# A change to a kernel

A Trainium2 kernel in raw Bass. Each change is traced through the code before it is run; then its result is given, and at the end why.

## The inputs

From the reference program:

~~~python
D_MODEL = 1024
BATCH = 1
SEQ = 256
DEPTH = 2
GRID_W = 64
CTX_LEN = 256
N_HEADS = 16
HEAD_DIM = D_MODEL // N_HEADS
NA_ROWS = 8
NA_COLS = 16
CONV_WIDTH = 3
FFN_HIDDEN = -(-8 * D_MODEL // (3 * 256)) * 256
EPS = 1e-6
NEG_INF = -1e30
DEPTH_2 = 1
N_ATTN_HEADS = 8
ATTN_HEAD_DIM = 64
KV_LATENT = 256
N_IDX_HEADS = 8
IDX_HEAD_DIM = 32
TOPK_MAX = 256
Q_BLOCK = 128
N_RWKV_HEADS = 8
RWKV_HEAD_DIM = 64
DECAY_LORA = 64
AAA_LORA = 64
GATE_LORA = 160
N_GROUPS = 4
EXPERTS_PER_GROUP = 8
N_EXPERTS = N_GROUPS * EXPERTS_PER_GROUP
D_EXPERT = 512
TOP_K_EXPERTS = 2
NORM_EPS = 1e-6
GN_EPS = 64e-5
ATTN_W = N_ATTN_HEADS * ATTN_HEAD_DIM
RWKV_W = N_RWKV_HEADS * RWKV_HEAD_DIM
IDX_Q_W = N_IDX_HEADS * IDX_HEAD_DIM
SHIFT_W = 3 * RWKV_W + DECAY_LORA + AAA_LORA + GATE_LORA
IN_SPLITS = (ATTN_W, KV_LATENT, IDX_Q_W, IDX_HEAD_DIM, N_IDX_HEADS, SHIFT_W, D_MODEL, D_MODEL)
IN_W = ATTN_W + KV_LATENT + IDX_Q_W + IDX_HEAD_DIM + N_IDX_HEADS + SHIFT_W + 2 * D_MODEL
def setup_inputs(seed=0):
    out = dict(first_inputs(seed))
    for name, value in second_inputs(seed + 1).items():
        if name != "x":
            out[name + "_2"] = value
    return out
def setup_inputs(seed=0):
    import zlib
    import numpy as np
    out = dict(_drawn_inputs(seed))
    spreads = {}
    factors = {'attn_q_norm': 8.0,
     'attn_k_norm': 8.0,
     'attn_rpb': 60.301,
     'mix_norm_g_2': 4.759,
     'kv_norm_g_2': 64.0,
     'q_norm_g_2': 64.0,
     'k_norm_g_2': 64.0,
     'rwkv_w2_2': 52.704,
     'rwkv_a0_2': 8.0,
     'rwkv_a2_2': 3.239,
     'rwkv_k_k_2': 64.0,
     'rwkv_k_a_2': 8.0,
     'rwkv_r_k_2': 2.752,
     'rwkv_ln_w_2': 64.0,
     'rwkv_ln_b_2': 64.0,
     'moe_norm_g_2': 22.905,
     'router_expert_bias_2': 64.0,
     'rwkv_w0_2': 8.0}
    for name, (base, spread) in spreads.items():
        noise = np.random.default_rng([zlib.crc32(name.encode()), seed]).standard_normal(out[name].shape)
        drawn = base * np.exp(spread * noise) if base else spread * noise
        out[name] = __import__('jax').numpy.asarray(drawn.astype(out[name].dtype))
    for name, factor in factors.items():
        out[name] = (out[name] * factor).astype(out[name].dtype)
    return out
~~~

## The kernel

This version passes the check below. Parts that the changes do not touch are left out, as marked.

~~~python
from contextlib import ExitStack
import numpy as np
import concourse.bass as bass
from concourse import mybir
F32 = mybir.dt.float32
ALU = mybir.AluOpType
ACT = mybir.ActivationFunctionType
AX = mybir.AxisListType
P = 128
D = 1024
KD = D // P
SEQ = 256
FH = 2816
KF = FH // P
# ... lines 15 to 18 left out
HEADS1 = 16
HEADS2 = 8
# ... lines 21 to 26 left out
EG = P // CAP
NGR = NE // EG
# ... lines 29 to 31 left out
RING = 24576
GRP = 512
NG = 6 * D // GRP
PE_G = 4
PARTS = 4
PG_BASE = [0, NG - PE_G, 2 * NG - PE_G, 3 * NG - PE_G]
STREAM = [
# ... lines 39 to 41 left out
    ("fin0", 22, 2048, 4, 3),
    ("fout0", 8, 2816, 4, 2),
# ... lines 44 to 50 stand in the diff
    ("lora", 1, 1536, 1, 1),
    ("branch", 4, 2048, 4, 2),
# ... lines 53 to 60 left out
NA_TOTAL = {"s": HEADS1, "max": 2 * HEADS1, "exp": 2 * HEADS1, "p": 2 * HEADS1, "pv": HEADS1, "o": HEADS1 // 2,
            "tr": 2 * HEADS1 + 10, "pt": 2 * HEADS1 + 10}
LANDED = {"conv": 4, "fin0": 4, "lora": 8, "wout": 6}
FOLD_H, FOLD_W = 5632, 9728
# ... lines 65 to 70 stand in the diff
def count_products():
    before, total = {}, 0
    for name, n, _, _, signals in STREAM:
        if name not in ("qkv", "kvup", "gsig"):
# ... lines 75 to 77 left out
def plan_stream():
    plan, owners, count, shared = {}, [], [0] * 11, {}
    for name, n, size, ring, _ in STREAM:
# ... lines 81 to 87 left out
        plan[name] = dict(n=n, size=size, ring=ring, first=first, base=list(count))
        for s in range(min(n, ring)):
            last = max(i for i in range(n) if i % ring == s)
            a, b = o0 + s * size, o0 + (s + 1) * size
            owners = [o for o in owners if not (a <= o[0] and o[1] <= b)]
            owners.append((a, b, len(plan) * 1000 + last, name, last))
            shared[s + d] = owners[-1]
            count[s + d] += 16 * (last // ring + 1)
        if name == "fin0":
            owners.append((FOLD_H, FOLD_W + 4096, len(plan) * 1000 + n - 1, name, n - 1))
        if name == "fout0":
# ... lines 99 to 104 stand in the diff
            owners.append((GATE_STORE, RING, len(plan) * 1000, name, 0))
    plan["end"] = list(count)
    return plan
VECS = [
    ("cs", 24), ("b_ada", 144), ("g_norm", 48), ("conv_w", 24), ("qk1", 2), ("qk2", 2), ("g_lat", 2),
    ("mu", 15), ("w0", 4), ("a0", 4), ("k_k", 4), ("k_a", 4), ("r_k", 4), ("ln_w", 4), ("ln_b", 4),
# ... lines 111 to 125 left out
def build(nc, xin, ada, cond, vecs, consts, colmask, dist, reset, rpb, rank_c, W, out):
    plan = plan_stream()
    MMB = count_products()
    with ExitStack() as ctx:
# ... lines 130 to 132 left out
        def sem(name):
            if name not in sems:
                sems[name] = ctx.enter_context(nc.semaphore(name))
            return sems[name]
        ring = sb("ring", RING)
        X = sb("X", 4096)
        A = sb("A", 20480)
# ... lines 140 to 150 left out
        PS = ctx.enter_context(nc.psum_tensor("PS", [P, 8, 512], F32))
# ... lines 152 to 159 left out
        def slot(stage, s, a, b, p0=0, p1=P):
            o = OFFSET.get(stage, 0) + plan[stage]["size"] * (s % plan[stage]["ring"])
            return ring[p0:p1, o + a:o + b]
        def slot_landed(eng, stage, s, turn=0):
            r = s % plan[stage]["ring"] + LANDED.get(stage, 0)
            eng.wait_ge(sem(f"landed{r}"), plan[stage]["base"][r] + 16 * (turn + s // plan[stage]["ring"] + 1))
# ... lines 166 to 177 left out
        def mod(layer, chunk, cond):
            o = layer * 96 + chunk * 2 + cond
            return MOD[:, o:o + 1]
        def mod2(layer, c0):
            return MOD[:, layer * 96 + 2 * c0:layer * 96 + 2 * (c0 + 8)].rearrange("p (k c) -> p k c", c=2)
        NORMS = [(0, 0, 2, 0), (24, 0, 2, 0), (0, 1, 2, 0), (24, 1, 1, 0), (0, 2, 1, 1), (24, 2, 1, 1)]
# ... lines 184 to 189 left out
        RB, _r = {}, 0
        for stage, _, _, s2 in RES:
# ... lines 192 to 207 left out
        def ada_steps(n):
            return 2 * PARTS * min(n, PG_BASE[1] + PE_G) + PARTS * max(n - PG_BASE[1] - PE_G, 0)
# ... lines 210 to 214 left out
        HID = A[:, 4096:15360]
# ... lines 216 to 258 left out
        TI, TIT = A[:, 18176:19200], A[:, 19200:20224]
# ... lines 260 to 290 left out
        FS = [ring[:, o:o + 1408].rearrange("p (k m) -> p k m", k=11) for o in FOLD_S]
        FHK = ring[:, 0:4096].rearrange("p (i k t) -> p i k t", i=4, k=4)
        FWK = [ring[:, 4096 + 2048 * b:6144 + 2048 * b].rearrange("p (i k m) -> p i k m", i=4, k=4) for b in range(2)]
        FWV = [ring[:, 8192 + 4096 * q:12288 + 4096 * q].rearrange("p (i k m) -> p i k m", i=4, k=4) for q in range(2)]
        H2 = A[:, 0:2048].rearrange("p (k s t) -> p k s t", k=KD, s=2)
        F1T = A[:, 2048:4096].rearrange("p (i k t) -> p i k t", i=4, k=4)
        F1W = [A[:, 9728:13824].rearrange("p (i k m) -> p i k m", i=4, k=4),
# ... lines 298 to 306 stand in the diff
        TM = SC[:, 0:512]
        MG = XE
# ... lines 309 to 370 left out
        def _(sp):
# ... lines 372 to 381 left out
            def consumed(name, i):
# ... lines 383 to 391 left out
                else:
                    sp.wait_ge(sem("product"), MMB[name] + (sig[name] * (i + 1)))
            for name, n, size, rg, k in STREAM:
                if name == "wout":
                    consumed("gsig", 7)
                for i in range(min(n, rg)):
                    prev = plan[name]["first"][i]
# ... lines 399 to 405 stand in the diff
                    sp.dma_start(V[:, V_LATER:NVEC], vecs[:, V_LATER:NVEC]).then_inc(sem("vecs_in"), 16)
                    sp.dma_start(C[:, C_LATER:NCONST], consts[:, C_LATER:NCONST]).then_inc(sem("consts_in"), 16)
# ... lines 408 to 465 left out
        def _(pool):
            def group_loads(n, parts=range(PARTS)):
                for q in parts:
                    if n:
                        before = ada_steps(n - 1)
                        pool.wait_ge(sem("ada_step"), before + (q + 1) * (ada_steps(n) - before) // PARTS)
                    pool.dma_start(ADA[q], ada[n * PARTS + q]).then_inc(sem(f"ada_in{q}"), 16)
# ... lines 473 to 475 left out
            def fold_conv(i):
                w = slot("conv", i, 0, 2048).rearrange("p (k g m) -> p g k m", k=KD, g=2)
                a11, a12, a21, a22 = w[:, 0, 0:4], w[:, 0, 4:8], w[:, 1, 0:4], w[:, 1, 4:8]
# ... lines 479 to 481 left out
                pool.wait_ge(sem("product"), MMB["ada0"] + 5 if i < 2 else MMB["conv"] + 3 * (i - 1))
                pool.tensor_tensor(f[0], a21, a22, ALU.add).then_inc(sem("cv_sums"), 1)
                pool.wait_ge(sem("cv_sums"), n + 1)
                pool.tensor_tensor(f[1], f[0], a11, ALU.subtract).then_inc(sem("cv_sums"), 1)
                pool.wait_ge(sem("cv_sums"), n + 2)
                pool.tensor_tensor(f[3], a12, f[1], ALU.subtract).then_inc(sem("cv_sums"), 1)
                pool.tensor_tensor(f[2], a11, a21, ALU.subtract).then_inc(sem("cv_sums"), 1)
            for i in range(1, 12):
                fold_conv(i)
                n, half = divmod(i - 1, 2)
# ... lines 492 to 497 left out
            def fold_weights(s):
                w = slot("fin0", s, 0, 2048).rearrange("p (k g m) -> p g k m", k=KD, g=2)
                a11, a12, a21, a22 = w[:, 0, 0:4], w[:, 0, 4:8], w[:, 1, 0:4], w[:, 1, 4:8]
# ... lines 501 to 503 left out
                    pool.wait_ge(sem("product"), MMB["cout"] + 4)
# ... lines 505 to 507 left out
                    pool.wait_ge(sem("product"), MMB["fin0"] + 3 * (s - 1))
                pool.tensor_tensor(f[:, 0], a21, a22, ALU.add).then_inc(sem("pool_made"), 1)
                pool.wait_ge(sem("pool_made"), 4 * s - 3)
                pool.tensor_tensor(f[:, 1], f[:, 0], a11, ALU.subtract).then_inc(sem("pool_made"), 1)
                pool.wait_ge(sem("pool_made"), 4 * s - 2)
                pool.tensor_tensor(f[:, 3], a12, f[:, 1], ALU.subtract).then_inc(sem("pool_made"), 1)
                pool.tensor_tensor(f[:, 2], a11, a21, ALU.subtract).then_inc(sem("pool_made"), 1)
            fold_weights(1)
            fold_weights(2)
            for s in range(3, 22):
                fold_weights(s)
                n, half = divmod(s - 3, 2)
                group_loads(PG_BASE[1] + 1 + n, range(2 * half, 2 * half + 2))
            def fold_out(i, third):
                w0 = slot("fout0", 2 * i, 0, 2816).rearrange("p (k m) -> p k m", k=KF)
                w1 = slot("fout0", 2 * i + 1, 0, 2816).rearrange("p (k m) -> p k m", k=KF)
                a11, a12, a21, a22 = w0[:, 0:11], w0[:, 11:22], w1[:, 0:11], w1[:, 11:22]
                done = MMB["fout0"] + 4 * (i - 1)
                n = 84 + 4 * i
                if third:
                    pool.wait_ge(sem("product"), done + 4 if i else MMB["fin0"] + 3 * 22)
                    pool.tensor_tensor(FS[2], a11, a21, ALU.subtract).then_inc(sem("pool_made"), 1)
# ... lines 530 to 532 left out
                pool.wait_ge(sem("product"), done + 3 if i else MMB["fin0"] + 3 * 20)
                pool.tensor_tensor(FS[0], a21, a22, ALU.add).then_inc(sem("pool_made"), 1)
                pool.wait_ge(sem("pool_made"), n + 1)
                pool.tensor_tensor(FS[1], FS[0], a11, ALU.subtract).then_inc(sem("pool_made"), 1)
                pool.wait_ge(sem("pool_made"), n + 2)
                pool.tensor_tensor(FS[3], a12, FS[1], ALU.subtract).then_inc(sem("pool_made"), 1)
            fold_out(0, False)
            group_loads(PG_BASE[1] + 10, range(2, 4))
            fold_out(0, True)
            group_loads(PG_BASE[1] + 11)
# ... lines 543 to 548 stand in the diff
            pool.wait_ge(sem("rpb_in"), 32)
            pool.wait_ge(sem("folded"), 137)
            pool.tensor_scalar(RPB, RPB, -1.0, None, ALU.mult).then_inc(sem("pool_made"), 1)
            for i, f in enumerate((0, 1, 2, 3, 5)):
                a11, a12, a21, a22, sums = kv_weights(f)
# ... lines 554 to 559 left out
                pool.tensor_tensor(sums[:, 0], a21, a22, ALU.add).then_inc(sem("pool_made"), 1)
                pool.wait_ge(sem("pool_made"), made + 1)
                pool.tensor_tensor(sums[:, 1], sums[:, 0], a11, ALU.subtract).then_inc(sem("pool_made"), 1)
                pool.wait_ge(sem("pool_made"), made + 2)
                pool.tensor_tensor(sums[:, 3], a12, sums[:, 1], ALU.subtract).then_inc(sem("pool_made"), 1)
                pool.tensor_tensor(sums[:, 2], a11, a21, ALU.subtract).then_inc(sem("pool_made"), 1)
                if i == 1:
                    pool.wait_ge(sem("pool_made"), KV0 + 1)
# ... lines 568 to 576 stand in the diff
                n = 3 * (j - 1)
                slot_landed(pool, "fin1", j)
                if j == 2:
                    pool.wait_ge(sem("h_ready"), HB[3] + KD)
                elif j > 2:
                    pool.wait_ge(sem("product"), MMB["fin1"] + 3 * (j - 1))
                pool.tensor_tensor(f[:, 0], a21, a22, ALU.add).then_inc(sem("pool_made"), 1)
                pool.wait_ge(sem("pool_made"), FOLDS + 2 + n + 1)
                pool.tensor_tensor(f[:, 1], f[:, 0], a11, ALU.subtract).then_inc(sem("pool_made"), 1)
                pool.wait_ge(sem("pool_made"), FOLDS + 2 + n + 2)
                pool.tensor_tensor(f[:, 3], a12, f[:, 1], ALU.subtract).then_inc(sem("pool_made"), 1)
            fold_fin1(1)
            fold_fin1(2)
            for j in range(3, 11):
# ... lines 591 to 599 stand in the diff
                pool.tensor_scalar(BIAS1[:, h, :], DIST[:, 1, :], 2.0 ** -(h + 1), None, ALU.mult).then_inc(
                    sem("pool_made"), 1)
# ... lines 602 to 619 left out
            pool.wait_ge(sem("product"), MMB["branch"] + 8)
            pool.dma_start(SC[:, 4032:4160 + CAP], rank_c).then_inc(sem("rank_in"), 16)
        @block.scalar
        def _(act):
# ... lines 624 to 637 left out
            def made_ahead(n, k):
                c0, layer, s2, cond = NORMS[n]
                act.wait_ge(sem("res_done"), RB[RES[n - 1][0]] + k * s2 + 1)
# ... lines 641 to 646 left out
            def norm(n):
                c0, layer, s2, cond = NORMS[n]
# ... lines 649 to 653 left out
                        act.wait_ge(sem("res_done"), RB[RES[n - 1][0]] + (k + 1) * s2)
# ... lines 655 to 663 left out
                    act.wait_ge(sem("product"), MMB["ada0"] + 4)
# ... lines 665 to 683 left out
                act.wait_ge(sem("product"), MMB["fin0"] + 3)
                act.activation(GATE[:, 256:512], PS[:, 0, 256:512], ACT.Silu).then_inc(sem("ffn_act"), 1)
# ... lines 686 to 688 left out
                    act.wait_ge(sem("product"), MMB["fin0"] + 3 * s + 1)
                    act.activation(FIRST, PS[:, 7, (s % 2) * 256:(s % 2) * 256 + 256], ACT.Copy).then_inc(sem("ffn_act"), 1)
                    act.wait_ge(sem("folded"), 4 + 5 * (s - 1) + 3)
                    act.activation(GATE, GATE, ACT.Silu).then_inc(sem("ffn_act"), 1)
# ... lines 693 to 695 left out
                act.wait_ge(sem("product"), MMB["fin1"] + 1)
                act.activation(GATE[:, 256:512], PS[:, 0, 256:512], ACT.Silu).then_inc(sem("ffn_act"), 1)
                def hidden(j):
                    act.wait_ge(sem("tr_att"), 2 * HEADS1 + j)
                    act.activation(HID[:, 512 * j:512 * j + 512], PS[:, 3 * (j % 2) + 1, :], ACT.Copy).then_inc(
                        sem("pt_att"), 1)
                for j in range(1, 11):
                    act.wait_ge(sem("product"), MMB["fin1"] + 3 * j + 1)
                    if j >= 2:
                        act.wait_ge(sem("folded"), F1_BASE + 4 + 5 * (j - 2) + 1)
                    act.activation(FIRST, PS[:, 7, (j % 2) * 256:(j % 2) * 256 + 256], ACT.Copy).then_inc(sem("ffn_act"), 1)
                    if j >= 2:
                        hidden(j - 1)
                    act.wait_ge(sem("folded"), F1_BASE + 4 + 5 * j)
                    act.activation(F1G[:, :, 0, :], F1G[:, :, 0, :], ACT.Silu).then_inc(sem("ffn_act"), 1)
                hidden(10)
            def head_norm(i, bank):
                _, _, T = HN[i]
# ... lines 714 to 718 left out
                    act.wait_ge(sem("folded"), folded_kv((i - 10) // 2, 3 + 2 * (i % 2)))
                elif i < 20:
                    act.wait_ge(sem("product"), MMB["win"] + (i - 16 + 5))
# ... lines 722 to 727 left out
            def head_root(i, stat):
                _, _, T = HN[i]
# ... lines 730 to 737 left out
                    act.wait_ge(sem("tr_att"), NA_TOTAL["tr"] + u + 1)
                    if u >= 4:
                        act.wait_ge(sem("pv_att"), NA_TOTAL["pv"] + u // 2 - 1)
                    act.activation(PT2[u % 4][:, 0:w], PS[:, 4 + u % 2, 0:w], ACT.Copy).then_inc(sem("pt_att"), 1)
# ... lines 742 to 745 left out
                        act.wait_ge(sem("tr_att"), NA_TOTAL["tr"] + u - 3)
# ... lines 747 to 755 left out
                    act.wait_ge(sem("tr_att"), u - 3)
# ... lines 757 to 761 left out
                    act.wait_ge(sem("tr_att"), u + 1)
                    if u >= 4:
                        act.wait_ge(sem("pv_att"), u // 2 - 1)
                    act.activation(p_na(u), PS[:, 4 + u % 2, :], ACT.Copy).then_inc(sem("pt_att"), 1)
# ... lines 766 to 821 left out
            act.wait_ge(sem("product"), MMB["conv"] + 1)
            act.activation(CV[0], PS[:, 0, :], ACT.Copy).then_inc(sem("c_copied"), 1)
            for i in range(1, 12):
                act.wait_ge(sem("product"), MMB["conv"] + 3 * i + 1)
# ... lines 826 to 831 left out
                act.wait_ge(sem("product"), MMB["fout0"] + 4 * i + 1)
                if i:
                    act.wait_ge(sem("folded"), 113 + 5 * (i - 1) + 1)
                act.activation(FIRST, PS[:, 7, (i % 2) * 256:(i % 2) * 256 + 256], ACT.Copy).then_inc(sem("ffn_act"), 1)
            act.wait_ge(sem("ada_step"), ada_steps(PG_BASE[2]))
            for k in range(6):
                made_ahead(2, k)
            act.wait_ge(sem("product"), MMB["fout0"] + 15)
# ... lines 840 to 843 left out
                    act.wait_ge(sem("folded"), folded_kv(f - 1, 1))
                act.activation(FIRST_KV, PS[:, 4, (f % 2) * 256:(f % 2) * 256 + 256], ACT.Copy).then_inc(sem("ffn_act"), 1)
# ... lines 846 to 862 left out
            na_exp(1)
            act.wait_ge(sem("v_mm"), 21)
# ... lines 865 to 870 stand in the diff
            def win_copy(i, bank):
                if i == 0:
# ... lines 873 to 875 left out
                act.wait_ge(sem("product"), MMB["win"] + (i + 1))
                act.activation(WIN[i], PS[:, bank, 0:SEQ], ACT.Copy).then_inc(sem("win_copied"), 1)
# ... lines 878 to 935 left out
                               ACT.Sigmoid, bias=vec("w0", m, m + 1)).then_inc(sem("lora_sig"), 1)
# ... lines 937 to 942 left out
            act.wait_ge(sem("product"), MMB["lora"] + (1))
# ... lines 944 to 996 left out
        def _(pe):
# ... lines 998 to 1009 left out
                mm.then_inc(sem("product"), 1)
# ... lines 1011 to 1016 left out
                mm.then_inc(sem("product"), 1)
# ... lines 1018 to 1078 left out
                mm.then_inc(sem("product"), 2)
# ... lines 1080 to 1084 left out
                    def fold(bank, half, left, right):
                        for k in range(4):
                            mm = pe.matmul(PS[:, bank, half * 256:half * 256 + 256], left[:, k], right[:, k],
                                           start=(k == 0), stop=(k == 3))
                        return mm
# ... lines 1090 to 1094 left out
                    fold(7, i % 2, w[:, 0, 0:4], H4[:, 0:4, 1, :]).then_inc(sem("product"), 1)
                    fold(b + 1, 1, w[:, 0, 4:8], H4[:, 4:8, 1, :])
                    pe.wait_ge(sem("cv_sums"), 4 * i)
# ... lines 1098 to 1100 left out
                    fold(b + 1, 0, f[1], CFH[:, 1]).then_inc(sem("product"), 1)
# ... lines 1102 to 1121 left out
                    def fold(bank, half, left, right):
                        for k in range(4):
                            mm = pe.matmul(PS[:, bank, half * 256:half * 256 + 256], left[:, k], right[:, k],
                                           start=(k == 0), stop=(k == 3))
                        return mm
# ... lines 1127 to 1144 left out
            def fin1_turned(j):
                pe.wait_ge(sem("hid_done"), 24 + j + 1)
                for q in range(4):
                    mm = pe.transpose(PS[:, 3 * (j % 2) + 1, q * P:(q + 1) * P], F1H[j % 2][:, q, :], ident)
                mm.then_inc(sem("tr_att"), 1)
            def ffn_in():
# ... lines 1151 to 1161 left out
                for j in range(1, 11):
                    slot_landed(pe, "fin1", j)
                    a11, a12, a21, a22 = fin1_weights(j)
                    f = F1W[j % 2]
                    b = 3 * (j % 2)
                    def fold(bank, half, tokens, weights):
                        for k in range(4):
                            mm = pe.matmul(PS[:, bank, half * 256:half * 256 + 256], tokens[:, k], weights[:, k],
                                           start=(k == 0), stop=(k == 3))
                        return mm
# ... lines 1172 to 1192 left out
            def ffn_out_folded():
                def fold(bank, half, left, right):
                    for k in range(11):
                        mm = pe.matmul(PS[:, bank, half * 256:half * 256 + 256], left[:, k], right[:, k],
                                       start=(k == 0), stop=(k == 10))
                    return mm
                for i in range(4):
                    slot_landed(pe, "fout0", 2 * i)
                    w0 = slot("fout0", 2 * i, 0, 2816).rearrange("p (k m) -> p k m", k=KF)
                    w1 = slot("fout0", 2 * i + 1, 0, 2816).rearrange("p (k m) -> p k m", k=KF)
# ... lines 1203 to 1214 left out
                    pe.wait_ge(sem("pool_made"), 84 + 4 * i + 4)
# ... lines 1216 to 1221 left out
                    if i < 3:
                        fold(b, 1, w1[:, 11:22], FT[3])
                        fold(b + 2, 0, FS[0], FT[0]).then_inc(sem("product"), 1)
                        fold(b + 2, 1, FS[2], FT[2]).then_inc(sem("product"), 1)
                    else:
                        fold(b + 2, 0, FS[0], FT[0])
                        fold(b + 2, 1, FS[2], FT[2]).then_inc(sem("product"), 1)
# ... lines 1229 to 1247 stand in the diff
                    if m % 4 == 0:
                        slot_landed(pe, stage, m // 4)
                    if m >= 4:
                        pe.wait_ge(sem("res_done"), RB[stage] + (m - 3) * s2)
                    for k in range(KD):
                        if stage == "cout" and m == 0:
# ... lines 1254 to 1563 left out
                def fold(bank, half, weights, tokens):
                    for k in range(4):
                        left, right = (weights[:, k], tokens[:, k]) if f < 3 else (tokens[:, k, o:o + P], weights[:, k])
                        mm = pe.matmul(PS[:, bank, half * 256:half * 256 + 256], left, right, start=(k == 0), stop=(k == 3))
                    return mm
# ... lines 1569 to 1912 left out
        def _(dve):
# ... lines 1914 to 1927 left out
            def ada_group(l, g, half=None):
                conds = (2,) if l == 2 else (0,) if l == 1 and g >= PE_G else (0, 1)
                n = ada_number(l, g)
                dve.wait_ge(sem("cond"), 2 if l < 2 else 3)
                for q in range(PARTS) if half is None else range(2 * half, 2 * half + 2):
                    m = PARTS * g + q
                    dve.wait_ge(sem(f"ada_in{q}"), 16 * (n + 1))
                    for c in conds:
                        done = ada_steps(n) + len(conds) * q
                        if c == 0 and len(conds) == 2 and done:
                            dve.wait_ge(sem("ada_step"), done - 1)
                        dve.tensor_tensor_reduce(out=JUNK if c == 0 and len(conds) == 2 else ADA[q], in0=ADA[q], in1=CR[:, c * D:(c + 1) * D], scale=1.0,
                                                 scalar=vec("b_ada", l * 48 + m, l * 48 + m + 1), op0=ALU.mult, op1=ALU.add,
                                                 accum_out=mod(l, m, min(c, 1))).then_inc(sem("ada_step"), 1)
# ... lines 1942 to 1948 left out
            def ada_ready(l, groups, norms=()):
                dve.wait_ge(sem("ada_step"), ada_steps(ada_number(l, groups)))
                gains(l, norms)
# ... lines 1952 to 1967 left out
            def norm(n):
# ... lines 1969 to 1973 left out
                for s in ((1, 0) if n == 1 else range(s2)):
# ... lines 1975 to 1978 left out
                    for k in range(KD):
                        a = n * 16 + 2 * k + cond + s
                        dve.scalar_tensor_tensor(out=normed(n)[:, k * T + s * SEQ:k * T + (s + 1) * SEQ],
                                                 in0=X[:, s * 2048 + k * SEQ:s * 2048 + (k + 1) * SEQ], scalar=AB[:, a:a + 1],
                                                 in1=PS[:, 7, s * SEQ:(s + 1) * SEQ], op0=ALU.mult,
# ... lines 1984 to 2005 stand in the diff
                dve.wait_ge(sem("folded"), 110)
                dve.tensor_tensor(FT[1], b22, FT[0], ALU.subtract).then_inc(sem("folded"), 1)
                dve.tensor_tensor(FT[2], b22, b12, ALU.subtract).then_inc(sem("folded"), 1)
                dve.wait_ge(sem("folded"), 111)
                dve.tensor_tensor(FT[3], b21, FT[1], ALU.subtract).then_inc(sem("folded"), 1)
                ada_group(1, 10)
                ada_ready(1, 10, (2, 3))
                def two(ap):
                    return ap.rearrange("p (s t) -> p s t", s=2)
                def twice(ap):
                    return ap.unsqueeze(1).to_broadcast([P, 2, SEQ])
                def add_to(m, s, part):
                    xs = X[:, s * 2048 + m * SEQ:s * 2048 + (m + 1) * SEQ]
                    dve.scalar_tensor_tensor(out=xs, in0=part, scalar=mod(0, 40 + m, s), in1=xs, op0=ALU.mult,
                                             op1=ALU.add).then_inc(sem("res_done"), 1)
                for i in range(4):
# ... lines 2022 to 2030 left out
                    dve.tensor_tensor(GATE[:, 0:256], UP[:, 0:256], PS[:, b, 0:256], ALU.add).then_inc(sem("folded"), 1)
                    dve.wait_ge(sem("folded"), n + 3)
                    dve.tensor_tensor(UP[:, 0:256], UP[:, 256:512], PS[:, b + 2, 0:256], ALU.add).then_inc(sem("folded"), 1)
# ... lines 2034 to 2036 left out
                    add_to(2 * i + 1, 0, UP[:, 0:256])
                    dve.wait_ge(sem("product"), MMB["fout0"] + 4 * i + 4)
                    last = PS[:, b, 256:512] if i < 3 else PS[:, 0, 0:256]
                    dve.tensor_tensor(UP[:, 256:512], UP[:, 256:512], last, ALU.add).then_inc(sem("folded"), 1)
                    dve.wait_ge(sem("folded"), n + 5)
                    add_to(2 * i + 1, 1, UP[:, 256:512])
# ... lines 2043 to 2049 stand in the diff
                b11, b12, b21, b22 = H4[:, 0:4, 1, :], H4[:, 0:4, 0, :], H4[:, 4:8, 1, :], H4[:, 4:8, 0, :]
                dve.tensor_tensor(FH4[:, 0], b12, b11, ALU.subtract).then_inc(sem("folded"), 1)
                dve.wait_ge(sem("folded"), 1)
                dve.tensor_tensor(FH4[:, 1], b22, FH4[:, 0], ALU.subtract).then_inc(sem("folded"), 1)
                dve.tensor_tensor(FH4[:, 2], b22, b12, ALU.subtract).then_inc(sem("folded"), 1)
                dve.wait_ge(sem("folded"), 2)
                dve.tensor_tensor(FH4[:, 3], b21, FH4[:, 1], ALU.subtract).then_inc(sem("folded"), 1)
                ada_ready(0, NG)
                dve.wait_ge(sem("u_made"), AHEAD_BASE[2])
                dve.wait_ge(sem("ffn_act"), 1)
                dve.tensor_tensor(HID[:, 0:512], GATE, PS[:, 1, :], ALU.mult).then_inc(sem("hid_done"), 1)
                dve.wait_ge(sem("hid_done"), 3)
                def two(ap):
                    return ap.rearrange("p (s t) -> p s t", s=2)
                def twice(ap):
                    return ap.unsqueeze(1).to_broadcast([P, 2, SEQ])
# ... lines 2066 to 2086 left out
            def ffn_in():
                ahead_out(3, GATE[:, 0:256])
                dve.wait_ge(sem("h_ready"), HB[3] + KD)
                b11, b12, b21, b22 = H2[:, 0:4, 1], H2[:, 0:4, 0], H2[:, 4:8, 1], H2[:, 4:8, 0]
# ... lines 2091 to 2096 left out
                def third(j):
                    a11, _, a21, _ = fin1_weights(j)
                    slot_landed(dve, "fin1", j)
                    dve.tensor_tensor(F1W[j % 2][:, 2], a11, a21, ALU.subtract).then_inc(sem("cv_sums"), 1)
                def two(ap):
                    return ap.rearrange("p (s t) -> p s t", s=2)
                def twice(ap):
                    return ap.unsqueeze(1).to_broadcast([P, 2, SEQ])
# ... lines 2105 to 2319 left out
            def twice(ap):
                return ap.unsqueeze(1).to_broadcast([P, 2, SEQ])
# ... lines 2322 to 2329 left out
            b11, b12, b21, b22 = H4[:, 0:4, 1, :], H4[:, 0:4, 0, :], H4[:, 4:8, 1, :], H4[:, 4:8, 0, :]
# ... lines 2331 to 2343 left out
            for i in range(1, 12):
# ... lines 2345 to 2361 left out
                pair, part = divmod(i, 3)
# ... lines 2363 to 2378 left out
            def kv_posts(f):
                d0, d1 = kv_rows(f)
                b = kv_bank(f)
                def two(ap):
                    return ap.rearrange("p (s t) -> p s t", s=2)
                def twice(ap):
                    return ap.unsqueeze(1).to_broadcast([P, 2, SEQ])
# ... lines 2386 to 2398 left out
            def kv_tokens(second):
                b11, b12, b21, b22 = H4[:, 0:4, 1, :], H4[:, 0:4, 0, :], H4[:, 4:8, 1, :], H4[:, 4:8, 0, :]
# ... lines 2401 to 2421 left out
            kv_posts(5)
            na_attention()
# ... lines 2424 to 2430 stand in the diff
            ahead_out(4, WIN[0])
            dve.wait_ge(sem("dist_in"), 16)
# ... lines 2433 to 2459 left out
            for r in range(TOPK // 8):
# ... lines 2461 to 2466 left out
                for t in range(2):
                    sco = SCO[:, t, 0:keys(t)]
# ... lines 2469 to 2475 stand in the diff
                link(dve.tensor_tensor(sel, sel, NEGM[:, t, 0:keys(t)], ALU.add))
                link(dve.tensor_tensor(BIAS1 if t else BIAS0, BIAS1 if t else BIAS1[:, :, P:2 * P],
                                       sel.unsqueeze(1).to_broadcast([P, HEADS2, keys(t)]), ALU.subtract))
            dsa_attention()
            dve.wait_ge(sem("pv_att"), NA_TOTAL["pv"] + HEADS2)
# ... lines 2481 to 2613 left out
            def two(i):
                return small[:, 2 * i:2 * i + 2]
# ... lines 2616 to 2780 left out
~~~

## The check

Each version is built for the chip and then run in the instruction-level simulator with its race detector on. The run must end, and the outputs must be finite and agree with the reference within bounds. A version can fail by a data race, a semaphore race, a deadlock, NaN or inf, wrong values, a read of memory that it has not written, or a refusal by the build. The simulator fills memory that was never written with NaN and refuses most reads of bytes that still belong to an earlier tile. The race detector takes semaphore waits and drains, with what follows from them, as order. Queue order serves between TensorE's matmuls and transposes, except in the row-tile case below; on another engine it does not order a compute instruction's write after an earlier compute instruction's read, whatever the distance. It also counts as data races, when nothing orders them, two engines on one PSUM bank and 32-partition quadrant, reads included; two matmuls from different row tiles of one tiling mode into one bank and quadrant; and two Pool instructions in which different Q7 cores both read or both write the same 16 partitions, the cores being counted from each operand's start partition. A wait on an engine's compute instruction covers its earlier compute instructions. Most reads of SBUF or PSUM bytes last written under another tensor's name are refused, padding included.

## Change 1, to the kernel above

~~~diff
--- before.py
+++ after.py
@@ -44,7 +44,7 @@
     ("qkv", 6, 4096, 6, 4),
     ("aout", 2, 4096, 6, 4),
     ("fin1", 11, 4096, 4, 3),
-    ("fout1", 8, 2816, 4, 1),
+    ("fout1", 8, 2816, 4, 2),
     ("win", 6, 4096, 6, 4),
     ("kvup", 1, 2048, 1, 1),
     ("gsig", 8, 2048, 8, 1),
@@ -65,6 +65,9 @@
 FOLDS = 4 * 30
 KV0 = 4 * 25
 F1_BASE = 137 + 5 * 7
+FO1_BASE = F1_BASE + 4 + 5 * 10 + 6
+FO1_POOL = FOLDS + 2 + 3 * 10
+EARLY_G = 4
 CONV_S = ((10244, 10756, 11268, 18944), (20480, 20992, 21504, 22016))
 GATE_CUTS = (0, 5, 9, 11, 12, 13, 14, 15, 16)
 FOLD_T, FOLD_S = 11264, (18304, 19712, 16896, 21120)
@@ -99,6 +102,8 @@
             owners.append((FOLD_T, RING - 2048, len(plan) * 1000 + n - 1, name, n - 1))
         if name == "fin1":
             owners.append((16384, 20480, len(plan) * 1000 + n - 1, name, n - 1))
+        if name == "fout1":
+            owners.append((12288, 19328, len(plan) * 1000 + n - 1, name, n - 1))
         if name == "qkv":
             owners.append((0, 16384, len(plan) * 1000 + n - 1, name, n - 1))
         if name == "wout":
@@ -298,9 +303,12 @@
                ring[:, 16384:20480].rearrange("p (i k m) -> p i k m", i=4, k=4)]
         F1H = [A[:, o:o + 512].rearrange("p (q t) -> p q t", q=4) for o in (13824, 14336)]
         F1G = ST3[:, 0:2, :].rearrange("p b (s g t) -> p (b s) g t", s=2, g=2)
-        FOUT1_BANKS = (3, 4, 5, 2)
-        F1_GROUPS = {1: 0, 3: 1, 6: 2, 8: 3}
-        FOUT1_GROUPS = {m: m + 4 for m in range(KD)}
+        F1_GROUPS = {1: 4, 3: 5, 5: 6, 6: 7, 8: 8, 9: 9}
+        HID1 = HID[:, 0:KF * SEQ].rearrange("p (k s t) -> p k s t", k=KF, s=2)
+        FO1T = [o.rearrange("p (k t) -> p k t", k=11) for o in (ring[:, 17920:19328], A[:, 2048:3456])]
+        FO1T += [HID1[:, 0:11, 0, :], X[:, 2048:3456].rearrange("p (k t) -> p k t", k=11)]
+        FO1S = [[t[:, o + 1408 * i:o + 1408 * i + 1408].rearrange("p (k m) -> p k m", k=11) for i in range(4)]
+                for t, o in ((ring, 12288), (A, 9728))]
         FIRST_KV = X[:, 3072:3328]
         GATE, UP, FIRST = ST3[:, 0, :], ST3[:, 1, :], ST3[:, 2, 0:256]
         SG = ring[:, GATE_STORE:RING].rearrange("p (m t) -> p m t", m=KD)
@@ -399,7 +407,7 @@
                     if prev is not None:
                         consumed(*prev)
                     if name in ("qkv", "win") and i == 5:
-                        groups = PG_BASE[2 if name == "qkv" else 3]
+                        groups = PG_BASE[2] + EARLY_G if name == "qkv" else PG_BASE[3]
                         sp.wait_ge(sem("ada_step"), ada_steps(groups))
                     load(name, i)
                 if name == "ada0":
@@ -543,6 +551,8 @@
             for i in range(1, 4):
                 fold_out(i, False)
                 fold_out(i, True)
+                group_loads(PG_BASE[2] + i - 1)
+            group_loads(PG_BASE[2] + 3)
             pool.wait_ge(sem("res_done"), RB["aout"])
             pool.dma_start(RPB, rpb).then_inc(sem("rpb_in"), 16)
             pool.dma_start(CM, colmask).then_inc(sem("rpb_in"), 16)
@@ -568,9 +578,8 @@
                     pool.tensor_tensor(RPB.rearrange("p (r c) -> p r c", c=64), RPB.rearrange("p (r c) -> p r c", c=64),
                                        CM.unsqueeze(1).to_broadcast([P, 96, 64]), ALU.subtract).then_inc(sem("pool_made"), 1)
             pool.wait_ge(sem("exp_att"), 2 * HEADS1)
-            pool.wait_ge(sem("ada_step"), ada_steps(PG_BASE[2]))
             pool.wait_ge(sem("v_mm"), 21)
-            group_loads(PG_BASE[2])
+            group_loads(PG_BASE[2] + EARLY_G)
             def fold_fin1(j):
                 a11, a12, a21, a22 = fin1_weights(j)
                 f = F1W[j % 2]
@@ -591,9 +600,31 @@
                 fold_fin1(j)
                 if j - 2 in F1_GROUPS:
                     group_loads(PG_BASE[2] + F1_GROUPS[j - 2] + 1)
-            for g in range(max(F1_GROUPS.values()) + 2, NG):
-                group_loads(PG_BASE[2] + g)
-            pool.wait_ge(sem("product"), MMB["fout1"] + (8))
+            def fold_fout1(i):
+                w0 = slot("fout1", 2 * i, 0, 2816).rearrange("p (k m) -> p k m", k=KF)
+                w1 = slot("fout1", 2 * i + 1, 0, 2816).rearrange("p (k m) -> p k m", k=KF)
+                a11, a12, a21, a22 = w0[:, 0:11], w0[:, 11:22], w1[:, 0:11], w1[:, 11:22]
+                f = FO1S[i % 2]
+                n = FO1_POOL + 3 * i
+                slot_landed(pool, "fout1", 2 * i)
+                slot_landed(pool, "fout1", 2 * i + 1)
+                if i == 0:
+                    pool.wait_ge(sem("product"), MMB["fin1"] + 3 * 10)
+                elif i == 1:
+                    pool.wait_ge(sem("tr_att"), 2 * HEADS1 + 10)
+                else:
+                    pool.wait_ge(sem("product"), MMB["fout1"] + 4 * (i - 2) + 3)
+                pool.tensor_tensor(f[0], a21, a22, ALU.add).then_inc(sem("pool_made"), 1)
+                pool.wait_ge(sem("pool_made"), n + 1)
+                pool.tensor_tensor(f[1], f[0], a11, ALU.subtract).then_inc(sem("pool_made"), 1)
+                pool.wait_ge(sem("pool_made"), n + 2)
+                pool.tensor_tensor(f[3], a12, f[1], ALU.subtract).then_inc(sem("pool_made"), 1)
+            fold_fout1(0)
+            for i in range(1, 4):
+                if i < 3:
+                    group_loads(PG_BASE[2] + 9 + i)
+                fold_fout1(i)
+            pool.wait_ge(sem("product"), MMB["fout1"] + 16)
             pool.dma_start(DIST.rearrange("p c t -> p (c t)"), dist).then_inc(sem("dist_in"), 16)
             pool.wait_ge(sem("dist_in"), 16)
             for h in range(HEADS2):
@@ -865,6 +896,10 @@
             na_attention()
             norm(3)
             ffn_in()
+            for i in range(4):
+                act.wait_ge(sem("product"), MMB["fout1"] + 4 * i + 1)
+                act.wait_ge(sem("folded"), FO1_BASE + 5 * (i - 1) + 1 if i else F1_BASE + 4 + 5 * 9 + 1)
+                act.activation(FIRST[:, 0:P], PS[:, 7, (i % 2) * 256:(i % 2) * 256 + P], ACT.Copy).then_inc(sem("ffn_act"), 1)
             act.wait_ge(sem("vecs_in"), 32)
             act.wait_ge(sem("consts_in"), 32)
             norm(4)
@@ -1229,19 +1264,55 @@
                         pe.wait_ge(sem("folded"), 113 + 5 * 3)
                         fold(0, 0, w1[:, 11:22], FT[3]).then_inc(sem("product"), 1)
             def ffn_out():
-                pe.wait_ge(sem("pt_att"), 2 * HEADS1 + 9)
-                for m in range(KD):
-                    slot_landed(pe, "fout1", m)
-                    if m >= 4:
-                        pe.wait_ge(sem("res_done"), RB["fout1"] + m - 3)
-                    for k in range(KF):
-                        if m == 0 and k == 14:
-                            fin1_turned(10)
-                        if m == 0 and k == 20:
-                            pe.wait_ge(sem("pt_att"), 2 * HEADS1 + 10)
-                        mm = pe.matmul(PS[:, FOUT1_BANKS[m % 4], 0:SEQ], slot("fout1", m, k * 128, k * 128 + 128),
-                                       HID[:, k * SEQ:(k + 1) * SEQ], start=(k == 0), stop=(k == KF - 1))
-                    mm.then_inc(sem("product"), 1)
+                def fold(bank, half, left, right, terms=range(11)):
+                    for k in terms:
+                        mm = pe.matmul(PS[:, bank, half * P:half * P + P], left[:, k], right[:, k],
+                                       start=(k == 0), stop=(k == 10))
+                    return mm
+                for i in range(4):
+                    w0 = slot("fout1", 2 * i, 0, 2816).rearrange("p (k m) -> p k m", k=KF)
+                    w1 = slot("fout1", 2 * i + 1, 0, 2816).rearrange("p (k m) -> p k m", k=KF)
+                    b = 3 - 3 * (i % 2)
+                    f = FO1S[i % 2]
+                    slot_landed(pe, "fout1", 2 * i)
+                    if i == 0:
+                        pe.wait_ge(sem("ffn_act"), 54 + 2 * 10)
+                        pe.wait_ge(sem("pt_att"), 2 * HEADS1 + 9)
+                    elif i == 1:
+                        pe.wait_ge(sem("folded"), F1_BASE + 4 + 5 * 10)
+                    else:
+                        pe.wait_ge(sem("folded"), FO1_BASE + 5 * (i - 1))
+                    if i:
+                        pe.wait_ge(sem("ffn_act"), 75 + i)
+                    fold(7, 2 * (i % 2), w0[:, 0:11], HID1[:, 0:11, 1, :]).then_inc(sem("product"), 1)
+                    if i == 0:
+                        pe.wait_ge(sem("folded"), F1_BASE + 4 + 5 * 9)
+                        fold(b + 1, 1, w0[:, 11:22], HID1[:, 11:22, 1, :], range(9))
+                        fin1_turned(10)
+                        pe.wait_ge(sem("pool_made"), FO1_POOL + 3)
+                        fold(b, 0, f[3], HID1[:, 11:22, 0, :], range(9))
+                        pe.wait_ge(sem("pt_att"), 2 * HEADS1 + 10)
+                        fold(b + 1, 1, w0[:, 11:22], HID1[:, 11:22, 1, :], range(9, 11))
+                        fold(b, 0, f[3], HID1[:, 11:22, 0, :], range(9, 11))
+                    else:
+                        fold(b + 1, 1, w0[:, 11:22], HID1[:, 11:22, 1, :])
+                        pe.wait_ge(sem("pool_made"), FO1_POOL + 3 * i + 3)
+                        fold(b, 0, f[3], HID1[:, 11:22, 0, :])
+                    pe.wait_ge(sem("cv_sums"), 54 + i + 1)
+                    if i == 0:
+                        pe.wait_ge(sem("folded"), FO1_BASE - 2)
+                    fold(b + 1, 0, f[1], FO1T[1]).then_inc(sem("product"), 1)
+                    fold(b + 2, 0, f[0], FO1T[0])
+                    if i == 0:
+                        pe.wait_ge(sem("folded"), FO1_BASE - 1)
+                    fold(b + 2, 1, f[2], FO1T[2]).then_inc(sem("product"), 1)
+                    slot_landed(pe, "fout1", 2 * i + 1)
+                    if i == 0:
+                        pe.wait_ge(sem("folded"), FO1_BASE)
+                    if i == 3:
+                        pe.wait_ge(sem("folded"), FO1_BASE + 5 * 3)
+                    last, half = (b, 1) if i < 3 else (3, 0)
+                    fold(last, half, w1[:, 11:22], FO1T[3]).then_inc(sem("product"), 1)
             def out_proj(stage, rhs_of, T):
                 s2 = T // SEQ
                 for m in range(KD):
@@ -1984,22 +2055,76 @@
                                                  op1=ALU.mult).then_inc(sem("scaled"), 1)
             def residual(i):
                 stage, c0, layer, s2 = RES[i]
-                if stage == "fout1":
-                    ada_ready(2, 4, (4,))
                 for m in range(KD):
-                    if stage == "fout1" and m in FOUT1_GROUPS:
-                        ada_group(layer + 1, FOUT1_GROUPS[m])
                     if stage == "cout" and 2 <= m < 6:
                         ada_group(0, 9 + m // 2, half=m % 2)
                     dve.wait_ge(sem("product"), MMB[stage] + (m + 1))
                     for s in range(s2):
                         xs = X[:, s * 2048 + m * SEQ:s * 2048 + (m + 1) * SEQ]
-                        bank = FOUT1_BANKS[m % 4] if stage == "fout1" else m % 4
-                        dve.scalar_tensor_tensor(out=xs, in0=PS[:, bank, s * SEQ:(s + 1) * SEQ],
+                        dve.scalar_tensor_tensor(out=xs, in0=PS[:, m % 4, s * SEQ:(s + 1) * SEQ],
                                                  scalar=mod(layer, c0 + m, (1 if layer == 2 else 0) + s), in1=xs,
                                                  op0=ALU.mult, op1=ALU.add).then_inc(sem("res_done"), 1)
-                if stage == "fout1":
-                    ada_ready(2, NG, (5,))
+            def ffn_out():
+                b11, b12, b21, b22 = HID1[:, 0:11, 1], HID1[:, 0:11, 0], HID1[:, 11:22, 1], HID1[:, 11:22, 0]
+                def third(i):
+                    w0 = slot("fout1", 2 * i, 0, 2816).rearrange("p (k m) -> p k m", k=KF)
+                    w1 = slot("fout1", 2 * i + 1, 0, 2816).rearrange("p (k m) -> p k m", k=KF)
+                    slot_landed(dve, "fout1", 2 * i)
+                    slot_landed(dve, "fout1", 2 * i + 1)
+                    if i == 1:
+                        dve.wait_ge(sem("tr_att"), 2 * HEADS1 + 10)
+                    if i >= 2:
+                        dve.wait_ge(sem("product"), MMB["fout1"] + 4 * (i - 2) + 3)
+                    dve.tensor_tensor(FO1S[i % 2][2], w0[:, 0:11], w1[:, 0:11], ALU.subtract).then_inc(sem("cv_sums"), 1)
+                def differences(a, b, n):
+                    dve.wait_ge(sem("folded"), n)
+                    dve.tensor_tensor(FO1T[1][:, a:b], b22[:, a:b], FO1T[0][:, a:b], ALU.subtract).then_inc(sem("folded"), 1)
+                    dve.tensor_tensor(FO1T[2][:, a:b], b22[:, a:b], b12[:, a:b], ALU.subtract).then_inc(sem("folded"), 1)
+                base = FO1_BASE - 6
+                dve.wait_ge(sem("pt_att"), 2 * HEADS1 + 9)
+                dve.tensor_tensor(FO1T[0], b12, b11, ALU.subtract).then_inc(sem("folded"), 1)
+                differences(0, 9, base + 1)
+                third(0)
+                dve.wait_ge(sem("pt_att"), 2 * HEADS1 + 10)
+                differences(9, 11, base + 1)
+                dve.wait_ge(sem("folded"), base + 4)
+                dve.tensor_tensor(FO1T[3], b21, FO1T[1], ALU.subtract).then_inc(sem("folded"), 1)
+                ada_ready(2, 10, (4,))
+                third(1)
+                def two(ap):
+                    return ap.rearrange("p (s t) -> p s t", s=2)
+                def twice(ap):
+                    return ap.unsqueeze(1).to_broadcast([P, 2, P])
+                def add_to(m, part):
+                    xs = X[:, m * SEQ:(m + 1) * SEQ]
+                    dve.scalar_tensor_tensor(out=xs, in0=part, scalar=mod(1, 40 + m, 0), in1=xs, op0=ALU.mult,
+                                             op1=ALU.add).then_inc(sem("res_done"), 1)
+                g, u = GATE[:, 0:256], UP[:, 0:256]
+                for i in range(4):
+                    b = 3 - 3 * (i % 2)
+                    n = FO1_BASE + 5 * i
+                    if i < 2:
+                        ada_group(2, 10 + i)
+                    dve.wait_ge(sem("product"), MMB["fout1"] + 4 * i + 2)
+                    dve.wait_ge(sem("ffn_act"), 75 + i + 1)
+                    dve.tensor_tensor(two(g), twice(FIRST[:, 0:P]), two(PS[:, b + 1, 0:256]), ALU.add).then_inc(sem("folded"), 1)
+                    dve.wait_ge(sem("product"), MMB["fout1"] + 4 * i + (4 if i < 3 else 3))
+                    dve.wait_ge(sem("folded"), n + 1)
+                    dve.tensor_tensor(two(u), twice(g[:, 0:P]), two(PS[:, b + 2, 0:256]), ALU.add).then_inc(sem("folded"), 1)
+                    dve.wait_ge(sem("folded"), n + 2)
+                    dve.tensor_tensor(g[:, 0:P], u[:, 0:P], PS[:, b, 0:P], ALU.add).then_inc(sem("folded"), 1)
+                    dve.wait_ge(sem("folded"), n + 3)
+                    dve.tensor_tensor(u[:, 0:P], u[:, P:256], PS[:, b + 2, 0:P], ALU.add).then_inc(sem("folded"), 1)
+                    add_to(2 * i, g)
+                    dve.wait_ge(sem("product"), MMB["fout1"] + 4 * i + 4)
+                    last = PS[:, b, P:256] if i < 3 else PS[:, 3, 0:P]
+                    dve.tensor_tensor(u[:, P:256], u[:, P:256], last, ALU.add).then_inc(sem("folded"), 1)
+                    dve.wait_ge(sem("folded"), n + 5)
+                    add_to(2 * i + 1, u)
+                    dve.wait_ge(sem("res_done"), RB["fout1"] + 2 * (i + 1))
+                    if i < 2:
+                        third(i + 2)
+                ada_ready(2, NG, (5,))
             def ffn_out_folded():
                 b11, b12, b21, b22 = HID4[:, 0:11, 1, :], HID4[:, 0:11, 0, :], HID4[:, 11:22, 1, :], HID4[:, 11:22, 0, :]
                 dve.tensor_tensor(FT[0], b12, b11, ALU.subtract).then_inc(sem("folded"), 1)
@@ -2043,7 +2168,12 @@
                     dve.wait_ge(sem("res_done"), RB["fout0"] + 4 * (i + 1))
                     if i == 0:
                         ada_group(1, 11)
-                ada_ready(1, NG)
+                        ada_ready(1, NG)
+                    elif i < 3:
+                        ada_group(2, i - 1)
+                    if i == 2:
+                        ada_group(2, 2)
+                        ada_group(2, 3)
             def ffn_in_folded():
                 ahead_out(1, GATE[:, 0:256])
                 dve.wait_ge(sem("h_ready"), HB[1] + 2 * KD)
@@ -2424,7 +2554,7 @@
             residual(2)
             norm(3)
             ffn_in()
-            residual(3)
+            ffn_out()
             dve.wait_ge(sem("vecs_in"), 32)
             dve.wait_ge(sem("consts_in"), 32)
             norm(4)
@@ -2469,7 +2599,7 @@
                     dve.wait_ge(sem("top"), 4 * r + 1 + t)
                     dve.match_replace(sco, MX8[:, t, :], sco, -3e38).then_inc(sem("top"), 1)
             dve.wait_ge(sem("top"), TOPK // 2)
-            dve.wait_ge(sem("pool_made"), FOLDS + 2 + 30 + HEADS2)
+            dve.wait_ge(sem("pool_made"), FO1_POOL + 3 * 4 + HEADS2)
             for t in range(2):
                 sel = SEL[:, t, 0:keys(t)]
                 link(dve.tensor_scalar(sel, SCO[:, t, 0:keys(t)], -2e38, NEG, ALU.is_gt, ALU.mult))
~~~

### Trace

1. Hunks in order.
- `fout1` signals go from 1 to 2 per slot: 16 products in 4 passes.
- `FO1_BASE`, `FO1_POOL` and `EARLY_G` are new constants.
- `plan_stream` gets an owner for ring 12288:19328.
- New views: `HID1` (A 4096:9728), `FO1T` (ring 17920:19328, A 2048:3456, HID1[0:11, 0], X 2048:3456), and `FO1S` (ring 12288:17920, A 9728:15360).
- SP waits for four more ada groups before qkv slot 5.
- Pool loads groups 0..3 of layer 2 in fout0, the rest in fin1 and fout1, and adds `fold_fout1`.
- ACT adds four `FIRST[:, 0:P]` copies from bank 7.
- PE `ffn_out` is replaced by a seven-product form in banks 0..5 and 7.
- DVE `residual` loses its fout1 branches. A new `ffn_out` uses `folded`, `cv_sums` and `res_done`. `ffn_out_folded` gains `ada_group(2, 0..3)`.
- A later `pool_made` threshold moves.

2. Algebra. Do the seven products give the right blocks? P1=a11·b11 goes to bank 7, P2=a12·b21 to (b+1, half 1), P3=f[3]·b22 to (b, 0), P6=f[1]·T1 to (b+1, 0), P5=f[0]·T0 to (b+2, 0), P7=f[2]·T2 to (b+2, 1), and a22·(b21−T1) to (b, 1). DVE forms g=[P1+P6, P1+P2] and u=[U2+P5, U2+P7]. Then g[0:P] becomes U4+P3=c12, u[0:P] becomes U3+P5=c22, and u[P:] becomes U3 plus the negated product=c21. The halves are (s=0, s=1), and b12/b22 are s=0, so g=[c12, c11] and u=[c22, c21] match `X[:, m*SEQ...]`. Values are right.

3. Token sums. FO1T[2] overwrites b12 in place. Does anyone still need b12? FO1T[0]=b12−b11 is awaited by `differences(0, 9, base + 1)`, and PE reads only HID1[0:11, 1], HID1[11:22, 1] and HID1[11:22, 0] as raw tokens. Increments from base=F1_BASE+54 are T0 1, T1a 2, T2a 3, T1b 4, T2b 5, T3 6. PE waits base+4 for T1, base+5 for T2, base+6 for T3. T3 is made after base+4, when T1b is complete. These close.

4. Hidden columns. `pt_att` 32+9 covers k 0..19 (two k per chunk), and `range(9)` on the 11:22 half reaches k=19. The last two wait for 32+10. The interrupted groups sit in banks 4 and 3, while `fin1_turned(10)` writes bank 1. Resuming with start false in untouched banks accumulates correctly, since `first_mm` clears only its own bank's bits, as the Trainium skill's PSUM page states.

5. Counters. `cv_sums`: 44 from eleven conv folds plus 10 from `third(j)` gives 54, so 54+i+1 fits. `pool_made`: three per pass from FO1_POOL=FOLDS+2+30, and f[3] of pass i is the (3i+3)th. `ffn_act`: PE waits 74 for the fin1 j=10 copy of FIRST, the Silu makes 75, and the new copies make 76+i. DVE waits 75+i+1 and PE waits 75+i for the previous copy. The printed numbers agree with one another; the base count lies partly in omitted lines.

6. Scratch reuse. Pool's pass 0 overwrites `f[0]`, `f[1]` and `f[3]` within ring 12288:17920, formerly fin1 slot 3 and F1W[1]; it waits for `MMB["fin1"] + 3 * 10`, all products through j=9. Pass 1 covers F1W[0] and both F1H, and waits for `tr_att` 2·16+10, issued on PE after fin1's products. Passes 2 and 3 wait for product 4(i−2)+3, after P7. DVE's `third` uses the same thresholds. f[2] of pass 0 follows the fin1 posts, whose product waits are in omitted lines.

7. PSUM banks. Pass 0 has b=3, pass 1 b=0, pass 2 b=3, pass 3 b=0. PE waits for FO1_BASE+5(i−1) before pass i≥2, so pass i−2 has been fully read. In passes 0..2 DVE waits for product 4i+4 before reading (b, 0), so the (b, 1) write is finished. In pass 3 the last product goes to bank 3 after FO1_BASE+15. Bank 7 halves alternate and PE waits for ACT's previous copy. No conflict appears here.

8. DVE chain over `g` and `u`, pass 0, n=FO1_BASE:
- op 1 writes g → n+1.
- wait n+1; op 2 writes u → n+2.
- wait n+2; op 3 writes g[0:P], reading u[0:P] → n+3.
- wait n+3; op 4 `dve.tensor_tensor(u[:, 0:P], u[:, P:256], PS[:, b + 2, 0:P], ALU.add)` → n+4.
- `add_to(2 * i, g)`, which waits on nothing.
- wait product 4; op 5 `dve.tensor_tensor(u[:, P:256], u[:, P:256], last, ALU.add)` → n+5.

Op 5 writes u[:, P:256], which op 4 reads. What orders that write after the read? The n+3 wait covers only ops 1..3. There is no n+4 wait before op 5.

9. Could the product wait carry the order indirectly? For i=0, PE's fourth product needs `slot_landed` and `folded` ≥ FO1_BASE; for i=1 and 2 PE has waited at most for FO1_BASE+5(i−1); for i=3, FO1_BASE+15, which is n of that pass. None reaches n+4. Loads do not depend on it either. `add_to` has no wait, so queue distance is all that remains, and the check says DVE queue order does not order a write after an earlier read. The later `dve.wait_ge(sem("folded"), n + 5)` comes after the write. The race is therefore in all four passes; pass 0 meets it first.

10. Ada ordering, for an earlier hang. In fout0, Pool loads layer-2 groups 0, 1, 2 after fold_out 1, 2, 3, then group 3 after group 2's steps. DVE runs (2,0) in pass 1, and (2,1), (2,2), (2,3) in pass 2. fold_out(3) needs pass-2 products, which PE issues without needing DVE past pass 1, so no cycle shows. SP's wait for groups through 3 is satisfied by these. Groups 4..9 run in fin1 and 10, 11 in passes 0 and 1, with loads issued between Pool folds 0, 1 and 2. Group 11's load follows fold_fout1(1), which needs its slots landed and `tr_att`; fold 2 needs pass-0 products. This progresses. The `cond` ≥ 3 producer is in omitted lines.

11. Forecast: numbers, counters and banks agree in what is printed, and no hang is visible. The write of `u[:, P:256]` with no order after op 4's read of it is present on every schedule, starting in pass 0 of `ffn_out`. A data race is expected to be reported.

Verdict before the run: it fails with a data race (chance of passing: 6 in 100).

### Result

The version passed the check. It also gave the right result on a Trainium2 chip.

## Why change 1 passed

A near version failed with a data race:

~~~text
PsumBankConflict: PSUM bank conflict (core 0): PE WRITE(PS) and the earlier Activation READ(PS) both use PSUM bank 7, partitions 0-31, and nothing orders them: the earlier instruction is Activation instruction #317 and engine PE is only synchronized with Activation instructions through #316.
Prior Instruction I-2007 : ACT Activation wait:S[folded]>=222 out=[dt.float32@A_set+16384:[[20480, 128], [1, 128]]] in=[dt.float32@PS_set+3584:[[4096, 128], [1, 128]], 0, 1, 0] func=ActivationFunctionType.Copy  update:S[ffn_act]++1
[cut]
~~~

From that version to this one:

~~~diff
--- before.py
+++ after.py
@@ -1283,4 +1283,6 @@
                     else:
                         pe.wait_ge(sem("folded"), FO1_BASE + 5 * (i - 1))
+                    if i:
+                        pe.wait_ge(sem("ffn_act"), 75 + i)
                     fold(7, 2 * (i % 2), w0[:, 0:11], HID1[:, 0:11, 1, :]).then_inc(sem("product"), 1)
                     if i == 0:
~~~

The tightest place is PSUM bank 7. PE writes it with `fold(7, 2 * (i % 2), ...)`, and ACT copies that result into `FIRST`. Alternating halves is no protection: the checker and the PSUM page both count a conflict by bank and 32-partition quadrant, not by column.

`FO1_BASE` is 172+4+50+6 = 232, and the first new copy waits for `folded` ≥ 172+4+45+1 = 222, the value in the message. Its input starts at 3584 = 7·512 and is 128 wide. The blamed read is therefore the pass-0 copy. The PE write is that of pass 1, the next write of bank 7. Its own wait was for `folded` ≥ 226, and PE had already waited for 232 in pass 0; neither count implies the copy. For i ≥ 2, `FO1_BASE + 5 * (i - 1)` covers the copy of pass i−2, not of pass i−1. The added `pe.wait_ge(sem("ffn_act"), 75 + i)` requires 76 at pass 1, which is the copy's own increment.

One point remains unexplained. Op 5 writes `u[:, P:256]` after op 4 has read it, and no printed wait between them covers op 4. The stated queue-order rule would call that unordered, yet the run reported nothing. The correct chip result fits the Trainium skill's in-order Vector engine, but does not prove an ordering guarantee.

The trace in hindsight. Steps 8 and 9 produced the wrong forecast. They read the code correctly: `dve.wait_ge(sem("folded"), n + 3)` precedes op 4, and nothing printed waits for n+4 before `dve.tensor_tensor(u[:, P:256], u[:, P:256], last, ALU.add)`. The error was to treat a report as certain. The passing run refutes that; the printed lines do not show why the checker accepts the pair. Certainty rested on the stated rule alone.

Step 7 closed the real danger in half a sentence, "PE waits for ACT's previous copy". It did not show that the `folded` waits behind pass 1 (226, and 232 from pass 0) leave out the copy's increment to 76, nor show that for i ≥ 2 the `folded` wait trails by one pass. The `folded` and `pool_made` counts, the algebra and the bank alternation recount correctly.

To carry over. When a product is ping-ponged between halves of one PSUM bank and another engine evacuates it, check that the writer waits for the immediately preceding read, since a wait for the pass two back leaves the bank conflict open.
